# A change to a kernel

A Trainium2 kernel in Tile for eight cores. Each change is traced through the code before it is run; then its result is given, and at the end why.

## The inputs

From the reference program:

~~~python
D_MODEL = 1024
BATCH = 1
SEQ = 2048
DEPTH = 1
CTX_LEN = 256
GRID_W = 64
D_INNER = 2 * D_MODEL
W_POOL = D_INNER // 2
W_SSD = D_INNER - W_POOL
POOL_WINDOWS = (2, 4, 8, 16)
N_POOL_GROUPS = len(POOL_WINDOWS)
POOL_GROUP_W = W_POOL // N_POOL_GROUPS
SSD_HEADDIM = 64
SSD_HEADS = W_SSD // SSD_HEADDIM
SSD_GROUPS = 4
SSD_HEADS_PER_GROUP = SSD_HEADS // SSD_GROUPS
D_STATE = 128
D_CONV = 4
CONV_LEFT = D_CONV // 2
CHUNK = 128
N_DIR = 2
GN = SSD_GROUPS * D_STATE
CONV_DIM = W_SSD + 2 * GN
OFF_POOL_Z = W_POOL
OFF_SSD_Z = 2 * W_POOL
OFF_XBC = 2 * W_POOL + W_SSD
OFF_DT = OFF_XBC + CONV_DIM
PROJ_DIM = OFF_DT + N_DIR * SSD_HEADS
EPS = 1e-6
kernel_name = "hybrid_pool_ssd_prefix_dit_block"
_first_inputs = setup_float32
_narrow_inputs = setup_float32
~~~

The reference program's inputs, by name, type and shape, before any split over the cores:

~~~text
x: bfloat16 [1, 2048, 1024]
c: bfloat16 [1, 1024]
ctx: bfloat16 [1, 256, 1024]
c_ctx: bfloat16 [1024]
norm_w: bfloat16 [1, 1024]
w_ada: bfloat16 [1, 1024, 3072]
b_ada: bfloat16 [1, 3072]
w_in: bfloat16 [1, 1024, 5152]
conv_w: bfloat16 [1, 4, 2048]
conv_b: bfloat16 [1, 2048]
a_log: bfloat16 [1, 2, 16]
dt_bias: bfloat16 [1, 2, 16]
d_skip: bfloat16 [1, 16]
ssd_norm_w: bfloat16 [1, 1024]
pool_w: bfloat16 [1, 4, 256, 256]
pool_scale: bfloat16 [1, 1024]
w_out: bfloat16 [1, 2048, 1024]
final_norm_w: bfloat16 [1024]
~~~

## The kernel

This version passes the check below. Parts that the changes do not touch are left out, as marked.

~~~python
import ml_dtypes
import numpy as np
from concourse import bass, mybir
from concourse.libnrt import PhysicalAddress, get_dma_mask_from_physical, logical_to_physical_core_id
BF = mybir.dt.bfloat16
F32 = mybir.dt.float32
AF = mybir.ActivationFunctionType
OP = mybir.AluOpType
G8 = [list(range(8))]
ALL = ("core_a", "core_b", "hbm")
GRP = ("core_a", "core_b")
EPS = 1e-6
def input_shard_spec():
    return {
        "ctx": (None, ALL, None),
        "w_ada": (None, None, ALL),
        "b_ada": (None, ALL),
        "a_log": (None, None, GRP),
        "dt_bias": (None, None, GRP),
        "d_skip": (None, GRP),
        "pool_w": (None, GRP, None, "hbm"),
        "pool_scale": (None, ALL),
    }
# ... lines 24 to 30 left out
    def box(n, w):
        m = np.zeros((n, n))
        for t in range(n):
            lo, hi = max(t - w // 2, 0), min(t + w - w // 2, n)
            m[lo:hi, t] = 1.0 / (hi - lo)
        return m
# ... lines 37 to 47 left out
def kernel(tc, ins, outs):
    nc = tc.nc
    out = outs[0]
    V, S, P, T = nc.vector, nc.scalar, nc.gpsimd, nc.tensor
# ... lines 52 to 63 left out
    with contextlib.ExitStack() as es:
        big = es.enter_context(tc.tile_pool(name="big", bufs=1))
        sb = es.enter_context(tc.tile_pool(name="sb", bufs=1))
        dr = es.enter_context(tc.tile_pool(name="dr", bufs=1, space=bass.MemoryType.DRAM))
        ps = es.enter_context(tc.tile_pool(name="ps", bufs=1, space=bass.MemoryType.PSUM))
        def mm_ps(name="mm"):
            return ps.tile([128, 512], F32, name=name, tag="mm", bufs=4)
        def tr_ps(name="tr", dt=BF, n=1024):
            return ps.tile([128, n], dt, name=name, tag="tr", bufs=2)
        def sm_ps(name="sm"):
            return ps.tile([128, 512], F32, name=name, tag="sm", bufs=2)
        xc = big.tile([32, 1024], BF, name="xc", offset=130144)
        nc.sync.dma_start(out=xc[:], in_=ins["ctx"][0])
        cb = sb.tile([128, 384], BF, name="cb")
        nc.sync.dma_start(out=cb[:], in_=cb_d[:])
        warm = sb.tile([1, 8], F32, name="warm")
        V.memset(warm[:], 0.0)
        S.activation(warm[:], warm[:], AF.Silu)
        rows1 = big.tile([24, 128], BF, name="rows1", offset=147552)
        rowsb = big.tile([3, 128], BF, name="rowsb", offset=142432)
# ... lines 84 to 87 left out
        xi = [big.tile([128, 1024], BF, name=f"xi{q}", offset=52800 + 2048 * q) for q in range(2)]
        for q in range(2):
            nc.sync.dma_start(out=xi[q][:], in_=x_in[0, bass.ds(pid * 128 + q * 1024, 128), :])
        wada = big.tile([128, 8, 384], BF, name="wada", offset=124000)
# ... lines 92 to 94 left out
        cf = big.tile([128, 384], F32, name="cf", offset=144480)
        wu = big.tile([128, 8, 256], BF, name="wu", offset=115808)
        wx = big.tile([128, 8, 256], BF, name="wx", offset=66560)
        wb = big.tile([128, 8, 128], BF, name="wb", offset=70656)
        wdz = big.tile([128, 8, 264], BF, name="wdz", offset=72704)
        wc = big.tile([128, 8, 128], BF, name="wc", offset=76928)
        wz = big.tile([128, 8, 128], BF, name="wz", offset=78976)
        S.dma_start(out=wx[:], in_=w_k[:, :, bass.ds(g * 256 + 3072, 256)])
        S.dma_start(out=wb[:], in_=w_k[:, :, bass.ds(g * 128 + 4096, 128)])
        dtb_in = sb.tile([1, 8], BF, name="dtb_in")
        nc.sync.dma_start(out=dtb_in[:], in_=ins["dt_bias"][:].rearrange("a d h -> a (d h)"))
        al_in = sb.tile([128, 8], BF, name="al_in")
        nc.sync.dma_start(out=al_in[:], in_=ins["a_log"][:].rearrange("a d h -> (a d h)").partition_broadcast(128))
        dsk_in = sb.tile([128, 4], BF, name="dsk_in")
        nc.sync.dma_start(out=dsk_in[:], in_=ins["d_skip"][0].partition_broadcast(128))
        hmask = sb.tile([128, 2], F32, name="hmask")
        nc.sync.dma_start(out=hmask[:], in_=half_d[bass.ds(half * 128, 128), :])
        nc.sync.dma_start(out=cf[:], in_=cf_d[:])
        wdt32 = big.tile([128, 8, 32], BF, name="wdt32", offset=147040)
        rows2 = big.tile([21, 128], BF, name="rows2", offset=147808)
# ... lines 115 to 119 left out
        P.dma_start(out=rows2[8:12, :], in_=cw[:, bass.ds(g * 128 + 1024, 128)])
        P.dma_start(out=rows2[12:16, :], in_=cw[:, bass.ds(g * 128 + 1536, 128)])
# ... lines 122 to 130 left out
        P.dma_start(out=rows2[20:21, :], in_=ins["pool_scale"][:])
        nwr = sb.tile([128, 256], BF, name="nwr")
# ... lines 133 to 135 left out
        cbr = sb.tile([128, 256], BF, name="cbr")
        V.memset(cbr[:], 0.0)
        P.dma_start(out=cbr[0:1, :], in_=cbias[bass.ds(g * 256, 256)].rearrange("(j p) -> j p", j=1))
        wlin = sb.tile([128, 2, 128], BF, name="wlin")
        ptab = sb.tile([128, 384], BF, name="ptab")
        ones_f = big.tile([128, 128], F32, name="ones_f", offset=146016)
        P.memset(ones_f[:], 1.0)
        ones_b = sb.tile([128, 128], BF, name="ones_b")
        P.memset(ones_b[:], 1.0)
        with tc.manual_schedule(engines={mybir.EngineType.DVE}):
            t1 = tr_ps("t1")
            T.transpose(t1[:, 0:24], rows1[:], ident[0:24, 0:24])
            ss = sb.tile([128, 3], F32, name="ss")
            rs = sb.tile([128, 3], F32, name="rs")
            V.memset(ss[:], 1.0)
            junk = [big.tile([128, 1024], BF, name=f"junk{q}", offset=o) for q, o in ((0, 63040), (1, 140384))]
# ... lines 152 to 155 left out
            cols1 = sb.tile([128, 24], F32, name="cols1")
            V.tensor_copy(cols1[:], t1[:, 0:24])
            silc = sb.tile([128, 2, 8], BF, name="silc")
# ... lines 159 to 169 left out
            hms = big.tile([128, 9, 8, 132], BF, name="hms", offset=148576)
            hcT = big.tile([128, 8, 32], BF, name="hcT", offset=65088)
            xn = [big.tile([128, 1024], BF, name=f"xn{q}", offset=56896 + 2048 * q) for q in range(3)]
            def rsqrt(dst, x, n=2):
                np_, w = x.shape[0], x.shape[1]
                uid[0] += 1
                hx = sb.tile([128, w], F32, name=f"rq_h{uid[0]}", tag=f"rq_h{w}", bufs=2)
                y = sb.tile([128, w], F32, name=f"rq_y{uid[0]}", tag=f"rq_y{w}", bufs=2)
                t = sb.tile([128, w], F32, name=f"rq_t{uid[0]}", tag=f"rq_t{w}", bufs=2)
# ... lines 179 to 200 left out
            colsb = sb.tile([128, 3], F32, name="colsb")
            V.tensor_copy(colsb[:], t3[:, 0:3])
            modo = sb.tile([128, 3, 2], F32, name="modo")
# ... lines 204 to 241 left out
        modv = sb.tile([128, 24, 2], F32, name="modv")
        hmA = big.tile([128, 8, 8, 132], BF, name="hmA", offset=0)
        hmB = big.tile([128, 8, 8, 132], BF, name="hmB", offset=16896)
        hmc = big.tile([128, 8, 8, 32], BF, name="hmc", offset=132192)
# ... lines 246 to 276 left out
        wo = big.tile([128, 16, 1024], BF, name="wo", offset=33792)
        wo_d = ins["w_out"][0].rearrange("(k p) c -> p k c", p=128)
        def other_half():
            P.tensor_copy(hms[:, 8, 0, 131:132], wz[:, 7, 0:1])
            with tc.collective(replica_groups=G8, shared_outs=[hmB[:]], sems=1, stream="in2") as cc:
# ... lines 282 to 287 left out
                cc.wait_inc(cc.sems[0], i3, acquire=[hmB[:]])
            P.tensor_copy(wo[:, 0:16:2, 0:1], hms[:, 8:9, 0, 131:132].broadcast_to([128, 8, 1]))
            for j in range(8):
                nc.sync.dma_start(out=wo[:, j * 2 : j * 2 + 2, :], in_=wo_d[:, j * 2 : j * 2 + 2, :])
        with tc.manual_schedule(engines={mybir.EngineType.DVE, mybir.EngineType.PE, mybir.EngineType.Activation, mybir.EngineType.Pool}):
            sh_b = sb.tile([128, 8, 2], BF, name="sh_b")
            V.tensor_copy(sh_b[:], modv[:, 0:8, :])
            A = sb.tile([128, 2, 8], F32, name="A")
# ... lines 296 to 301 left out
            wctx = big.tile([128, 8, 384], BF, name="wctx", offset=81024)
            wdtc = big.tile([128, 8, 8], BF, name="wdtc", offset=148064)
            wlat = big.tile([128, 8, 904], BF, name="wlat", offset=101344)
# ... lines 305 to 313 left out
            bcol = sb.tile([128, 5, 2], F32, name="bcol")
            def bias_col(js):
                bp = sm_ps("bp")
                for n, j in enumerate(js):
                    for k in range(8):
                        T.matmul(
                            bp[:, 2 * n : 2 * n + 2],
                            wsrc[j][:, k, woff[j] : woff[j] + 128],
                            sh_b[:, k, :],
                            start=(k == 0),
                            stop=(k == 7),
                        )
                V.tensor_copy(bcol[:, js[0] : js[-1] + 1, :], bp[:, 0 : 2 * len(js)])
            bias_col([0, 1, 2])
            grow = sb.tile([128, 1024], BF, name="grow")
            dgs = []
            for k in range(8):
                dg = big.tile([128, 128], BF, name=f"dg{k}", offset=140384 + 256 * k)
                P.tensor_scalar(dg[:], ident, modv[:, 16 + k, 0:1], None, OP.mult)
                dgs.append(dg)
            hmn = big.tile([128, 8, 256], BF, name="hmn", offset=136288)
# ... lines 335 to 345 left out
            brow_zs = big.tile([128, 264], BF, name="brow_zs", offset=142944)
            V.memset(brow_zs[:], 0.0)
            V.tensor_copy(brow_zs[0:1, 8:264], brow_ps[0:1, 16:272])
            dtrow = sb.tile([1, 2, 8], F32, name="dtrow")
# ... lines 350 to 356 left out
            uT = [big.tile([128, 1027], BF, name=f"uT{t}", offset=87296 + 2080 * t) for t in range(4)]
            uTc = [big.tile([128, 259], BF, name=f"uTc{t}", offset=95616 + 544 * t) for t in range(3)]
# ... lines 359 to 374 left out
            for kk in range(2):
                gp = mm_ps("gp")
                for k in range(4):
                    T.matmul(gp[:, k * 128 : k * 128 + 128], ones_b[:], dgs[kk * 4 + k][:], start=True, stop=True)
                S.copy(grow[:, kk * 512 : kk * 512 + 512], gp[:])
            dtb_ps = sm_ps("dtb_ps")
            T.matmul(dtb_ps[:, 0:16], ones_f[0:1, :], dtrow[:].rearrange("p c m -> p (c m)"), start=True, stop=True)
            dtb = sb.tile([128, 2, 8], F32, name="dtb")
            V.tensor_copy(dtb[:], dtb_ps[:, 0:16])
            hal = sb.tile([128, 8, 4], BF, name="hal")
# ... lines 385 to 393 left out
            cols2 = sb.tile([128, 21], F32, name="cols2")
            V.tensor_copy(cols2[:], t2[:, 0:21])
            diag = big.tile([128, 16, 128], BF, name="diag", offset=97248)
# ... lines 397 to 403 left out
            diagd = sb.tile([128, 4, 128], BF, name="diagd")
            dsk = sb.tile([128, 4], F32, name="dsk")
            V.tensor_copy(dsk[:], dsk_in[:])
            mneg = sb.tile([128, 256], BF, name="mneg")
            V.tensor_scalar(mneg[:], cb[:, 128:384], 1e30, -1e30, OP.mult, OP.add)
            a8 = sb.tile([128, 8], F32, name="a8")
            dtv = sb.tile([128, 10, 8], F32, name="dtv")
            zs = sb.tile([128, 8, 256], BF, name="zs")
# ... lines 412 to 434 left out
            def project(q, t):
                pl = mm_ps("pl")
                for k in range(8):
                    T.matmul(
                        pl[:],
                        wlat[:, k, ccols[t] : ccols[t] + 128],
                        hmA[:, 4 * q : 4 * q + 4, k, 0:128],
                        start=(k == 0),
                        stop=(k == 7),
                    )
                return q, t, pl
            def evac(qtp):
                q, t, pl = qtp
                dst = uT[t][:, 2 + 512 * q : 514 + 512 * q]
                if t == 3 or t == 2:
                    S.activation(dst, pl[:], AF.Identity, bias=bcol[:, t, 0:1])
                else:
                    V.tensor_scalar(dst, pl[:], bcol[:, t, 0:1], None, OP.add)
            pls = [project(0, 2), project(0, 3), project(0, 0)]
            dta = sb.tile([128, 10, 8], F32, name="dta")
            e_ = sb.tile([128, 10, 8], F32, name="e_")
            lg = sb.tile([128, 10, 8], F32, name="lg")
            po = sb.tile([128, 10, 8], F32, name="po")
            mk = sb.tile([128, 10, 8], mybir.dt.uint32, name="mk")
            dt = sb.tile([128, 10, 8], F32, name="dt")
            adt = sb.tile([128, 10, 8], F32, name="adt")
# ... lines 461 to 473 left out
            lnd = sb.tile([128, 8, 8], F32, name="lnd")
            acl = sb.tile([128, 8, 8], F32, name="acl")
# ... lines 476 to 482 left out
            ac = sb.tile([128, 20, 8], F32, name="ac")
# ... lines 484 to 489 left out
            acT_ps = ps.tile([128, 512], F32, name="acT_ps", tag="sm", bufs=2)
            T.transpose(acT_ps[0:64, 0:128], ac[:, 2:10, :].rearrange("p c m -> p (c m)"), cf[:, 0:128])
            acT = sb.tile([64, 128], F32, name="acT")
            V.tensor_copy(acT[:], acT_ps[0:64, 0:128])
            eaT = big.tile([64, 128], BF, name="eaT", offset=148192)
            S.activation(eaT[:], acT[:], AF.Exp)
            ea_d = dr.tile([64, 128], BF, name="ea_d")
            nc.sync.dma_start(out=ea_d[:], in_=eaT[:])
            ac_d = dr.tile([64, 128], F32, name="ac_d")
# ... lines 499 to 501 left out
            dcy = sb.tile([128, 10, 8], F32, name="dcy")
            S.activation(dcy[:], tot, AF.Exp)
            tmp = sb.tile([128, 10, 8], F32, name="tmp")
            wst = sb.tile([128, 10, 8], F32, name="wst")
# ... lines 506 to 509 left out
            tots = sb.tile([128, 8, 8], F32, name="tots")
            V.tensor_copy(tots[:, :, 0:4], tot[:, 9:1:-1, 0:4])
            V.tensor_copy(tots[:, :, 4:8], tot[:, 2:10, 4:8])
            aft = sb.tile([128, 9, 8], F32, name="aft")
# ... lines 514 to 517 left out
            wend = sb.tile([128, 8, 8], F32, name="wend")
# ... lines 519 to 540 left out
            SC = [big.tile([128, 2, 8, 128], BF, name=f"SC{i}", offset=sc_o[i]) for i in range(8)]
            ar_o = [132192, 136288, 140384, 144480, 148576, 87296, 91392, 132192]
            segs = {}
            def decay(i, after=None):
                AR = big.tile([128, 8, 128], F32, name=f"AR{i}", offset=ar_o[i])
# ... lines 546 to 556 left out
            def decay_mask(i):
                AR = segs[i]
                av = AR[:].rearrange("p (d h) l -> p d h l", d=2)
                V.tensor_tensor(
                    av,
                    av,
                    mneg[:].rearrange("p (d l) -> p d l", d=2).unsqueeze(2).broadcast_to([128, 2, 4, 128]),
                    OP.add,
                )
            def decay_bias(i):
                AR = segs[i]
                P.tensor_tensor(AR[:], AR[:], acl[:, i, :].unsqueeze(2).broadcast_to([128, 8, 128]), OP.add)
                biased.add(i)
            biased = set()
            def decay_exp(i):
                if i in biased:
                    S.activation(SC[i][:, 0], segs[i][:], AF.Exp)
                    return
                for m in range(8):
                    S.activation(SC[i][:, 0, m, :], segs[i][:, m, :], AF.Exp, bias=acl[:, i, m : m + 1])
            for i in (3, 4, 0, 1, 2):
                decay(i)
            zp = sb.tile([128, 2048], BF, name="zp")
            def nat(a, n):
                return half * (2 * n) + n * a if a < 2 else (1 - half) * (2 * n) + n * (a - 2)
            def zp_block(a):
                src = hmA if a < 2 else hmB
                pz = mm_ps("pzp")
                for k in range(8):
                    T.matmul(
                        pz[:],
                        wlat[:, k, 776:904],
                        src[:, 4 * (a % 2) : 4 * (a % 2) + 4, k, 0:128],
                        start=(k == 0),
                        stop=(k == 7),
                    )
                S.activation(zp[:, bass.ds(nat(a, 512), 512)], pz[:], AF.Identity, bias=bcol[:, 4, 0:1])
            for j in range(7, 12):
                P.tensor_tensor(wo[:, j, :], wo[:, j, :], grow[:], OP.mult)
            def wo_gate(j):
                V.tensor_tensor(wo[:, j, :], wo[:, j, :], grow[:], OP.mult)
            BT = sb.tile([128, 10, 128], BF, name="BT")
            CT = sb.tile([128, 8, 128], BF, name="CT")
            xt = sb.tile([128, 10, 256], BF, name="xt")
            Bt = sb.tile([128, 10, 128], BF, name="Bt")
            def conv_ch(t, src, o, n, dst):
                pv = mm_ps("pv")
                for k in range(4):
                    T.matmul(pv[:, 0:n], diag[:, t * 4 + k, :], src[:, o + k : o + k + n], start=(k == 0), stop=(k == 3))
                S.activation(dst, pv[:, 0:n], AF.Silu, bias=cbcol[t])
            def conv_tok(src, o, i):
                pv = mm_ps("pvt")
                for t in range(2):
                    for k in range(4):
                        T.matmul(
                            pv[:, t * 128 : t * 128 + 128],
                            src[t][:, o + k : o + k + 128],
                            diag[:, t * 4 + k, :],
                            start=(k == 0),
                            stop=False,
                        )
                    T.matmul(
                        pv[:, t * 128 : t * 128 + 128],
                        ones_b[:],
                        cbr[:, t * 128 : t * 128 + 128],
                        start=False,
                        stop=True,
                    )
                S.activation(xt[:, i, :], pv[:, 0:256], AF.Silu)
            hctx = sb.tile([128, 512], F32, name="hctx")
            def weigh(eng, dst, i, w):
                eng.tensor_tensor(
                    dst.rearrange("p (d h c) -> p d h c", d=2, h=4),
                    xt[:, i, :].rearrange("p (h c) -> p h c", h=4).unsqueeze(1).broadcast_to([128, 2, 4, 64]),
                    w.rearrange("p (d h) -> p d h", d=2).unsqueeze(3).broadcast_to([128, 2, 4, 64]),
                    OP.mult,
                )
            xw = [
                big.tile([128, 512], BF, name=f"xw{i}", offset=(160864 + 1024 * i if i < 2 else 152672 + 1024 * (i - 2)))
                for i in range(10)
            ]
            def bcast8(ap):
                return ap.unsqueeze(2).broadcast_to([128, 8, 64])
            def v8(ap):
                return ap.rearrange("p (m c) -> p m c", m=8)
            def bt_rows(i0, n):
                tb = tr_ps("tb")
                for i in range(n):
                    T.transpose(tb[:, i * 128 : i * 128 + 128], BT[:, i0 + i, :], ident)
                S.copy(Bt[:, i0 : i0 + n, :], tb[:, 0 : n * 128])
            def ctx_state(s_):
                pst = sm_ps("pst")
                T.matmul(pst[:, 0:256], Bt[:, s_, :], xw[s_][:, 0:256], start=True, stop=True)
                T.matmul(pst[:, 256:512], Bt[:, 1 - s_, :], xw[1 - s_][:, 256:512], start=True, stop=True)
                if s_ == 0:
                    V.tensor_copy(hctx[:], pst[:])
                else:
                    V.tensor_tensor(v8(hctx[:]), v8(hctx[:]), bcast8(dcx[:]), OP.mult)
                    V.tensor_tensor(hctx[:], hctx[:], pst[:], OP.add)
            dcx = sb.tile([128, 8], F32, name="dcx")
            V.tensor_copy(dcx[:, 0:4], dcy[:, 1, 0:4])
            V.tensor_copy(dcx[:, 4:8], dcy[:, 0, 4:8])
            wsel = sb.tile([128, 8, 4], F32, name="wsel")
            asel = sb.tile([128, 4], F32, name="asel")
            V.tensor_copy(wsel[:], wend[:, :, bass.ds(half * 4, 4)])
            V.tensor_copy(asel[:], aft[:, 8, bass.ds(half * 4, 4)])
            xes = []
            def end_weigh(i):
                xe = big.tile([128, 256], BF, name=f"xe{i}", offset=162912 + 512 * (i % 4))
                V.tensor_tensor(
                    xe[:].rearrange("p (h c) -> p h c", h=4),
                    xt[:, 2 + i, :].rearrange("p (h c) -> p h c", h=4),
                    wsel[:, i, :].unsqueeze(2).broadcast_to([128, 4, 64]),
                    OP.mult,
                )
                xes.append(xe)
            def end_state(i):
                T.matmul(zend[:, 0:256], Bt[:, 2 + i, :], xes[i][:], start=(i == 0), stop=(i == 7))
            conv_ch(2, uTc[2], 0, 256, BT[:, 0:2, :])
            for i in range(2):
                conv_tok(uTc, i * 128, i)
                weigh(V, xw[i][:], i, wst[:, i, :])
            conv_ch(2, uT[2], 0, 512, BT[:, 2:6, :])
            bt_rows(0, 2)
            conv_ch(2, uT[2], 512, 512, BT[:, 6:10, :])
            ctx_state(0)
            conv_ch(3, uT[3], 0, 512, CT[:, 0:4, :])
            ctx_state(1)
            for i in (3, 4, 0):
                decay_mask(i)
                decay_bias(i)
            conv_ch(3, uT[3], 512, 512, CT[:, 4:8, :])
            conv_tok(uT, 0, 2)
            def carry(i):
                P.tensor_tensor(SC[i][:, 1], SC[i][:, 1], CT[:, i : i + 1, :].broadcast_to([128, 8, 128]), OP.mult)
            for i in range(4):
                carry(i)
            zend = mm_ps("zend")
            bt_rows(2, 4)
            for i in range(8):
                if i > 0:
                    conv_tok(uT, i * 128, 2 + i)
                if i == 2:
                    bt_rows(6, 4)
                end_weigh(i)
                if i in (1, 2):
                    decay_mask(i)
                if i >= 2:
                    end_state(i - 2)
            end_state(6)
            end_state(7)
            htmp = sb.tile([128, 256], F32, name="htmp")
            esel = sb.tile([128, 256], BF, name="esel")
            V.tensor_tensor(
                htmp[:, 0:256].rearrange("p (h c) -> p h c", h=4),
                hctx[:, bass.ds(half * 256, 256)].rearrange("p (h c) -> p h c", h=4),
                asel[:].unsqueeze(2).broadcast_to([128, 4, 64]),
                OP.mult,
            )
            V.tensor_tensor(esel[:], htmp[:, 0:256], zend[:, 0:256], OP.add)
            ercv = big.tile([128, 8, 256], BF, name="ercv", offset=97248)
            with tc.collective(replica_groups=G8, shared_outs=[ercv[:]], sems=1, stream="st") as cc:
                inc = cc.remote_dma_broadcast_einops(
                    ercv[:], esel[:], remote_sem=cc.sems[0], repeat="R p f -> S p R f"
                )
                cc.wait_inc(cc.sems[0], inc, acquire=[ercv[:]])
            Gms = []
            def gram(b):
                gps = mm_ps("gps")
                for j in range(4):
                    i = b * 4 + j
                    T.matmul(gps[:, j * 128 : j * 128 + 128], BT[:, 2 + i, :], CT[:, i, :], start=True, stop=True)
                Gm = big.tile([128, 4, 128], BF, name=f"Gm{b}", offset=162912 + 1024 * b)
                S.copy(Gm[:], gps[:])
                for j in range(4):
                    Gms.append(Gm[:, j, :])
            for i in (5, 6):
                decay(i, esel)
            gram(0)
            gram(1)
            wuT = big.tile([128, 2, 1024], BF, name="wuT", offset=119904)
            for cc_ in range(2):
                tw = tr_ps(f"tw{cc_}")
                for k in range(8):
                    T.transpose(
                        tw[:, k * 128 : k * 128 + 128], wu[:, k, cc_ * 128 : cc_ * 128 + 128], ident
                    )
                S.copy(wuT[:, cc_, :], tw[:])
            def masked(i, eng=V):
                eng.tensor_tensor(
                    SC[i][:, 0], SC[i][:, 0], Gms[i].unsqueeze(1).broadcast_to([128, 8, 128]), OP.mult
                )
            wul = big.tile([128, 8, 128], BF, name="wul", offset=160864)
            for kk in range(2):
                wp = mm_ps("wp")
                for k in range(4):
                    for cc_ in range(2):
                        T.matmul(
                            wp[:, k * 128 : k * 128 + 128],
                            wuT[:, cc_, (kk * 4 + k) * 128 : (kk * 4 + k) * 128 + 128],
                            wlin[:, cc_, :],
                            start=(cc_ == 0),
                            stop=(cc_ == 1),
                        )
                V.tensor_tensor(
                    wul[:, kk * 4 : kk * 4 + 4, :],
                    wp[:].rearrange("p (k c) -> p k c", k=4),
                    A[:, 0, kk * 4 : kk * 4 + 4].unsqueeze(2).broadcast_to([128, 4, 128]),
                    OP.mult,
                )
            vA = big.tile([128, 16, 128], BF, name="vA", offset=115808)
            def pool_in(b):
                src, r0 = (hmA if b < 2 else hmB), (b % 2) * 4
                pv = mm_ps("pva")
                for j in range(4):
                    for k in range(8):
                        T.matmul(
                            pv[:, j * 128 : j * 128 + 128],
                            src[:, r0 + j, k, 0:128],
                            wul[:, k, :],
                            start=(k == 0),
                            stop=(k == 7),
                        )
                S.copy(vA[:, b * 4 : b * 4 + 4, :], pv[:])
            for i in (2, 9, 3, 8):
                weigh(V, xw[i][:], i, wst[:, i, :])
            for i in (4, 7, 5, 6):
                weigh(P, xw[i][:], i, wst[:, i, :])
            carry(4)
            carry(5)
            decay_exp(3)
            decay_exp(4)
            pool_in(0)
            decay_exp(0)
            dcp = sb.tile([128, 8, 8], F32, name="dcp")
            V.tensor_copy(dcp[:, :, 0:4], dcy[:, 2:10, 0:4])
            V.tensor_copy(dcp[:, :, 4:8], dcy[:, 9:1:-1, 4:8])
            hb = big.tile([128, 8, 512], BF, name="hb", offset=144480)
            hcur = sb.tile([128, 512], F32, name="hcur0", tag="hcur", bufs=1)
            V.tensor_copy(hcur[:], hctx[:])
            oth = g * 2 + 1 - half
            V.tensor_copy(
                hcur[:].rearrange("p (d c) -> p d c", d=2)[:, bass.ds(1 - half, 1), :],
                ercv[:, bass.ds(oth, 1), :],
            )
            psts = []
            def rec_mm(s_):
                pst = sm_ps("pst")
                T.matmul(pst[:, 0:256], Bt[:, 2 + s_, :], xw[2 + s_][:, 0:256], start=True, stop=True)
                T.matmul(pst[:, 256:512], Bt[:, 9 - s_, :], xw[9 - s_][:, 256:512], start=True, stop=True)
                psts.append(pst)
            def rec_step(s_, hcur):
                V.tensor_copy(hb[:, s_, 0:256], hcur[:, 0:256])
                V.tensor_copy(hb[:, 7 - s_, 256:512], hcur[:, 256:512])
                if s_ == 7:
                    return hcur
                pst = psts[s_]
                if s_ % 3 == 2:
                    hnew = sb.tile([128, 512], F32, name=f"hcur{s_ + 1}", tag="hcur", bufs=1)
                else:
                    hnew = big.tile([128, 512], F32, name=f"hcur{s_ + 1}", offset=119904 + 2048 * (s_ % 3))
                V.tensor_tensor(v8(hnew[:]), v8(hcur[:]), bcast8(dcp[:, s_, :]), OP.mult)
                V.tensor_tensor(hnew[:], hnew[:], pst[:], OP.add)
                return hnew
            def pool_rows(b):
                for half_, dst in ((0, rb), (1, nv)):
                    pr = mm_ps("pr")
                    for j in range(4):
                        T.matmul(
                            pr[:, j * 128 : j * 128 + 128],
                            vA[:, b * 4 + j, :],
                            ptab[:, half_ * 128 : half_ * 128 + 128],
                            start=True,
                            stop=True,
                        )
                    o = dst[:, :, bass.ds(nat(b, 8), 8)].rearrange("p c r -> p r c")
                    i_ = pr[:].rearrange("p (r c) -> p r c", r=8)
                    if half_ == 0:
                        V.tensor_copy(o, i_)
                    else:
                        S.copy(o, i_)
            def pool_cols(b8):
                tb = tr_ps("tbp")
                for b in range(8):
                    c0 = (b8 * 8 + b) * 4
                    T.transpose(
                        tb[:, b * 128 : b * 128 + 128],
                        rb[:, c0 : c0 + 4, :].rearrange("p c r -> p (c r)"),
                        ident,
                    )
                V.tensor_copy(tB[:, b8 * 8 : b8 * 8 + 8, :], tb[:])
            def pool_out(a):
                pf = mm_ps("pf")
                for b in range(4):
                    c0 = a * 16 + b * 4
                    T.matmul(
                        pf[:, b * 128 : b * 128 + 128],
                        ident,
                        nv[:, c0 : c0 + 4, :].rearrange("p c r -> p (c r)"),
                        start=True,
                        stop=False,
                    )
                    T.matmul(
                        pf[:, b * 128 : b * 128 + 128], tB[:, a * 4 + b, :], ptab[:, 256:384], start=False, stop=True
                    )
                for h in range(2):
                    V.scalar_tensor_tensor(
                        psnd[:].rearrange("p q s (h t) -> p h t q s", h=2)[:, h, a * 16 : a * 16 + 16],
                        pf[:].rearrange("p (c r) -> p c r", c=16)[:, :, h * 16 : h * 16 + 16].rearrange(
                            "p c (q s) -> p c q s", q=2
                        ),
                        cols2[:, 20:21],
                        zp[:].rearrange("p (h q s c) -> p h c q s", h=2, q=2, c=64)[:, h, a * 16 : a * 16 + 16],
                        OP.mult,
                        OP.mult,
                    )
            def pool_exchange():
                with tc.collective(replica_groups=G8, shared_outs=[prcv[:]], sems=1, stream="po") as cc:
                    inc = cc.remote_dma_broadcast_einops(
                        prcv[:], psnd[:], remote_sem=cc.sems[0], rearrange="R p q S t -> S p q R t"
                    )
                    cc.wait_inc(cc.sems[0], inc, acquire=[prcv[:]])
            gss, gts, pys = [None, None], [None] * 8, {}
            def ssd_chunk(i):
                q, j = i // 4, i % 4
                if j == 0:
                    gss[q] = sb.tile([128, 2, 4], F32, name="gs", tag="gs", bufs=2)
                py = sm_ps("py")
                for h in range(4):
                    o_ = py[:, h * 64 : h * 64 + 64]
                    xh = xt[:, 2 + i, h * 64 : h * 64 + 64]
                    T.matmul(o_, diagd[:, h, :], xh, start=True, stop=False)
                    for d in range(2):
                        m = d * 4 + h
                        T.matmul(o_, SC[i][:, 0, m, :], xh, start=False, stop=False)
                        T.matmul(o_, SC[i][:, 1, m, :], hb[:, i, m * 64 : m * 64 + 64], start=False, stop=(d == 1))
                pys[i] = py
            def ssd_gate(i):
                q, j = i // 4, i % 4
                py = pys[i]
                gt = big.tile([128, 256], BF, name=f"gt{i}", offset=(31232 if q == 0 else 136288) + 512 * j)
                V.tensor_tensor(gt[:], py[:, 0:256], zs[:, i, :], OP.mult)
                jg = big.tile([128, 256], BF, name=f"jg{i}", offset=33280)
                S.activation(jg[:], gt[:], AF.Square, scale=1.0 / 16.0, accum_out=gss[q][:, 0, j : j + 1])
                gts[i] = gt
            def ssd_norm(q):
                gs = gss[q]
                V.tensor_scalar(gs[:, 0, :], gs[:, 0, :], EPS, None, OP.add)
                rsqrt(gs[:, 1, :], gs[:, 0, :])
                for j in range(4):
                    gt = gts[q * 4 + j]
                    V.scalar_tensor_tensor(gt[:], gt[:], gs[:, 1, j : j + 1], nwr[:], OP.mult, OP.mult)
            def ssd_send(q):
                snd = big.tile([128, 2, 8, 64], BF, name=f"snd{q}", offset=12288 + 2048 * q)
                rcv = big.tile([128, 2, 8, 64], BF, name=f"rcv{q}", offset=160864 + 2048 * q)
                for j in range(4):
                    gt = gts[q * 4 + j]
                    tg = tr_ps("tg")
                    for t in range(2):
                        T.transpose(tg[:, t * 128 : t * 128 + 128], gt[:, t * 128 : t * 128 + 128], ident)
                    S.copy(
                        snd[:, :, 2 * j : 2 * j + 2, :].rearrange("p c s t -> p c (s t)"),
                        tg[:, 0:256].rearrange("p (c l) -> p c l", c=2),
                    )
                with tc.collective(replica_groups=G8, shared_outs=[rcv[:]], sems=1, stream=f"ss{q}") as cc:
                    inc = cc.remote_dma_broadcast_einops(
                        rcv[:], snd[:], remote_sem=cc.sems[0], rearrange="R p c S t -> S p c R t"
                    )
                    cc.wait_inc(cc.sems[0], inc, acquire=[rcv[:]])
                return rcv
            accs = {}
            def out_pool(q, n):
                po_ = mm_ps("po")
                T.matmul(po_[:], ident, xo[q][:, n * 512 : n * 512 + 512], start=True, stop=False)
                for r in range(8):
                    T.matmul(po_[:], prcv[:, q, r, :], wo[:, r, n * 512 : n * 512 + 512], start=False, stop=False)
                accs[q, n] = po_
            def out_ssd(q, n, rcv, fs, jk):
                po_ = accs[q, n]
                pn = rcv[:].rearrange("p c r t -> p c (r t)")
                for gg in range(4):
                    for c in range(2):
                        T.matmul(
                            po_[:],
                            pn[:, c, gg * 128 : gg * 128 + 128],
                            wo[:, 8 + gg * 2 + c, n * 512 : n * 512 + 512],
                            start=False,
                            stop=(gg == 3 and c == 1),
                        )
                S.activation(
                    jk[:, n * 512 : n * 512 + 512], po_[:], AF.Square, scale=1.0 / 32.0, accum_out=fs[:, n : n + 1]
                )
            def finish(q, rcv):
                jk = big.tile([128, 1024], BF, name=f"jk{q}", offset=140384)
                ots = [
                    big.tile([128, 512], BF, name=f"ot{q}{n}", offset=(142432, 138336)[q] + 1024 * n) for n in range(2)
                ]
                fs = sb.tile([128, 2], F32, name=f"fs{q}")
                fr = sb.tile([128, 2], F32, name=f"fr{q}")
                for n in range(2):
                    out_ssd(q, n, rcv, fs, jk)
                V.scalar_tensor_tensor(fr[:, 0:1], fs[:, 0:1], EPS, fs[:, 1:2], OP.add, OP.add)
                rsqrt(fr[:, 1:2], fr[:, 0:1])
                for n in range(2):
                    V.scalar_tensor_tensor(
                        ots[n][:], accs[q, n][:], fr[:, 1:2], fw[:, n * 512 : n * 512 + 512], OP.mult, OP.mult
                    )
                return ots
            def collect(q, ots):
                ogs = [
                    big.tile([128, 8, 512], BF, name=f"og{q}{n}", offset=(66560, 144480)[q] + 8192 * n) for n in range(2)
                ]
                with tc.collective(
                    replica_groups=G8, shared_outs=[ogs[0][:], ogs[1][:]], sems=2, stream=f"out{q}"
                ) as cc:
                    for arm in tc.SwitchCoreId([mybir.EngineType.Pool]):
                        base = arm.logical - arm.logical % 8
                        r = arm.logical % 8
                        ph = logical_to_physical_core_id(base, arm.node_id_4, trn_type="TRN2")
                        pa = PhysicalAddress.from_phys(ph, node_id=arm.node_id_4)
                        for n in range(2):
                            cc.remote_dma(
                                ogs[n][:, r, :],
                                ots[n][:],
                                remote_sem=cc.sems[n],
                                pid=pa.pnc,
                                routing_id=pa.rid,
                                dma_engine_mask=get_dma_mask_from_physical(arm.pa.phys, ph),
                            )
                        if r == 0:
                            m = sum(
                                bin(
                                    get_dma_mask_from_physical(
                                        logical_to_physical_core_id(base + k, arm.node_id_4, trn_type="TRN2"), ph
                                    )
                                ).count("1")
                                for k in range(8)
                            )
                            for n in range(2):
                                cc.wait_inc(cc.sems[n], m, acquire=[ogs[n][:]])
                o_v = out[0].rearrange("(h q r t) d -> h q t r d", h=2, q=2, r=8)
                with tc.If(pid == 0):
                    for n in range(2):
                        for h in range(2):
                            nc.sync.dma_start(
                                out=o_v[h, q, :, :, n * 512 : n * 512 + 512], in_=ogs[n][h * 64 : h * 64 + 64, :, :]
                            )
            decay(7)
            rec_mm(0)
            rec_mm(1)
            zp_block(0)
            hcur = rec_step(0, hcur)
            wo_gate(0)
            decay_exp(1)
            rec_mm(2)
            zp_block(1)
            hcur = rec_step(1, hcur)
            wo_gate(1)
            carry(6)
            decay_exp(2)
            rec_mm(3)
            pool_in(1)
            decay_mask(5)
            hcur = rec_step(2, hcur)
            wo_gate(2)
            carry(7)
            decay_mask(6)
            rec_mm(4)
            pool_in(2)
            hcur = rec_step(3, hcur)
            wo_gate(3)
            masked(3, P)
            decay_exp(5)
            rec_mm(5)
            zp_block(2)
            decay_mask(7)
            hcur = rec_step(4, hcur)
            masked(4, P)
            rec_mm(6)
            decay_exp(6)
            pool_in(3)
            decay_exp(7)
            hcur = rec_step(5, hcur)
            masked(1)
            zp_block(3)
            hcur = rec_step(6, hcur)
            hcur = rec_step(7, hcur)
            masked(0)
            masked(2)
            for j in range(4, 7):
                P.tensor_tensor(wo[:, j, :], wo[:, j, :], grow[:], OP.mult)
            rb = big.tile([128, 64, 32], BF, name="rb", offset=0)
            nv = big.tile([128, 64, 32], BF, name="nv", offset=4096)
            tB = big.tile([128, 16, 128], BF, name="tB", offset=8192)
            psnd = big.tile([128, 2, 8, 128], BF, name="psnd", offset=16896)
            prcv = big.tile([128, 2, 8, 128], BF, name="prcv", offset=20992)
            xo = [big.tile([128, 1024], BF, name=f"xo{q}", offset=25088 + 2048 * q) for q in range(2)]
            for q in range(2):
                for h in range(2):
                    nc.sync.dma_start(
                        out=xo[q][h * 64 : h * 64 + 64, :],
                        in_=x_in[0, bass.ds(pid * 64 + (h * 1024 + q * 512), 64), :],
                    )
            fw = big.tile([128, 1024], BF, name="fw", offset=29184)
            nc.sync.dma_start(out=fw[:], in_=ins["final_norm_w"][:].partition_broadcast(128))
            for b in range(4):
                pool_rows(b)
            S.activation(zp[:], zp[:], AF.Silu)
            ssd_chunk(0)
            ssd_gate(0)
            ssd_chunk(1)
            ssd_gate(1)
            masked(5, P)
            masked(6, P)
            masked(7, P)
            pool_cols(0)
            pool_cols(1)
            ssd_chunk(2)
            ssd_gate(2)
            pool_out(0)
            pool_out(1)
            ssd_chunk(3)
            ssd_gate(3)
            pool_out(2)
            pool_out(3)
            pool_exchange()
            for j in range(12, 16):
                P.tensor_tensor(wo[:, j, :], wo[:, j, :], grow[:], OP.mult)
            ssd_norm(0)
            ssd_chunk(4)
            ssd_chunk(5)
            out_pool(0, 0)
            r0 = ssd_send(0)
            ssd_gate(4)
            ssd_gate(5)
            ssd_chunk(6)
            ssd_gate(6)
            ssd_chunk(7)
            ssd_gate(7)
            out_pool(0, 1)
            ssd_norm(1)
            o0 = finish(0, r0)
            r1 = ssd_send(1)
            out_pool(1, 0)
            collect(0, o0)
            out_pool(1, 1)
            o1 = finish(1, r1)
            collect(1, o1)
~~~

## The check

Each version is built for the chip and then run in the instruction-level simulator with its race detector on. The run must end, and the outputs must be finite and agree with the reference within bounds. A version can fail by a data race, a semaphore race, a deadlock, NaN or inf, wrong values, a read of memory that it has not written, or a refusal by the build. The simulator fills memory that was never written with NaN and refuses most reads of bytes that still belong to an earlier tile. Tile gives a tile its slot at its first write; tiles of one tag take their slots in the order in which the code first writes them, while other ready work may be reordered; a deadlock over slots is found when the kernel is built.

## Change 1, to the kernel above

~~~diff
--- before.py
+++ after.py
@@ -806,9 +806,11 @@
                 T.matmul(pst[:, 256:512], Bt[:, 9 - s_, :], xw[9 - s_][:, 256:512], start=True, stop=True)
                 psts.append(pst)
             def rec_step(s_, hcur):
-                V.tensor_copy(hb[:, s_, 0:256], hcur[:, 0:256])
-                V.tensor_copy(hb[:, 7 - s_, 256:512], hcur[:, 256:512])
+                def keep():
+                    V.tensor_copy(hb[:, s_, 0:256], hcur[:, 0:256])
+                    V.tensor_copy(hb[:, 7 - s_, 256:512], hcur[:, 256:512])
                 if s_ == 7:
+                    keep()
                     return hcur
                 pst = psts[s_]
                 if s_ % 3 == 2:
@@ -817,6 +819,7 @@
                     hnew = big.tile([128, 512], F32, name=f"hcur{s_ + 1}", offset=119904 + 2048 * (s_ % 3))
                 V.tensor_tensor(v8(hnew[:]), v8(hcur[:]), bcast8(dcp[:, s_, :]), OP.mult)
                 V.tensor_tensor(hnew[:], hnew[:], pst[:], OP.add)
+                keep()
                 return hnew
             def pool_rows(b):
                 for half_, dst in ((0, rb), (1, nv)):
@@ -1018,18 +1021,15 @@
             pool_in(1)
             decay_mask(5)
             hcur = rec_step(2, hcur)
-            wo_gate(2)
             carry(7)
             decay_mask(6)
             rec_mm(4)
             pool_in(2)
             hcur = rec_step(3, hcur)
-            wo_gate(3)
             masked(3, P)
             decay_exp(5)
             rec_mm(5)
             zp_block(2)
-            decay_mask(7)
             hcur = rec_step(4, hcur)
             masked(4, P)
             rec_mm(6)
@@ -1037,6 +1037,7 @@
             pool_in(3)
             decay_exp(7)
             hcur = rec_step(5, hcur)
+            decay_mask(7)
             masked(1)
             zp_block(3)
             hcur = rec_step(6, hcur)
@@ -1069,6 +1070,8 @@
             masked(5, P)
             masked(6, P)
             masked(7, P)
+            for j in range(2, 4):
+                P.tensor_tensor(wo[:, j, :], wo[:, j, :], grow[:], OP.mult)
             pool_cols(0)
             pool_cols(1)
             ssd_chunk(2)
~~~

### Trace

1. The hunks in order:
   - `rec_step`: the two copies into `hb` move into `keep()`, called after `hnew` is formed (first when `s_ == 7`).
   - `wo_gate(2)` and `wo_gate(3)` leave the DVE stream.
   - `decay_mask(7)` leaves the place after `zp_block(2)` and returns after `rec_step(5, hcur)`, touching `AR7`.
   - Pool gains `wo[:, j, :] *= grow` for j = 2, 3, after `masked(7, P)`.

2. Does `keep()` read a state already overwritten? `hcur` inside it is the parameter of that call and is not rebound; the new tile is named `hnew`.
   - s_=0: reads `hcur0` (tag `hcur`), writes `hcur1` at 119904.
   - s_=1: reads 119904, writes `hcur2` at 121952.
   - s_=2: reads 121952, writes `hcur3` in the one tag slot, where `hcur0` had its last read in call 0.
   - s_=5: reads `hcur5` at 121952, writes `hcur6` in the tag slot, after `hcur3` was last read in call 3.
   - s_=6: reads the tag slot, writes `hcur7` at 119904.
   - s_=7: only keeps.

   Each tile is 512 × 4 = 2048 bytes, so 119904 and 121952 do not overlap, and `vA` ends at 115808 + 4096 = 119904. The old tile is never the new one.

3. Can the later copies cycle with the single `hcur` slot? At s_=2 the slot needs the reads of `hcur0`, all issued in call 0, including its `keep()`. DVE is listed in `manual_schedule`, so those reads precede the allocation. No cycle arises. `hb` rows s_ and 7 - s_ are all written by call 7, before `ssd_chunk(0)` reads them.

4. Are rows 2 and 3 of `wo` gated exactly once? The printed loops give 0, 1 by `wo_gate`; 2, 3 by the new loop; 4..6, 7..11 and 12..15 by Pool. Each occurs once. The operands are SBUF bf16 tiles, legal on Pool; `grow` comes from `S.copy(grow..., gp[:])` well before. The first reader is `out_pool(0, 0)` with `wo[:, r, ...]`, traced later, so Tile sees the write before the read. The new Pool work sits between `masked(7, P)` and the 12..15 loop. Its inputs are `wo` and `grow`, neither dependent on the later pooling, so no wait points back.

5. What does `decay_exp(7)` now consume? `decay_bias` runs only for 3, 4, 0, so 7 is not in `biased`, and the loop issues eight activations: `S.activation(SC[i][:, 0, m, :], segs[i][:, m, :], AF.Exp, bias=acl[:, i, m : m + 1])`. Before the change, `decay_mask(7)` preceded them in code. Now the order is `pool_in(3)`, `decay_exp(7)`, `rec_step(5)`, `decay_mask(7)`. The reads of `AR7` come first, and the mask's write becomes a write after read that Tile orders behind them. No race arises, but the mask reaches `AR7` too late.

6. Does another printed line apply the mask to chunk 7? `mneg` holds 0 or -1e30, from `1e30, -1e30, OP.mult, OP.add`. `gram` copies `gps` unmasked into `Gm`, and `masked(7, P)` only multiplies `SC[7][:, 0]` by `Gms[7]`. No printed line reads `AR7` after the late mask. `decay` is partly left out; the separate `decay_mask` for every chunk is the printed mask step. So both triangles of all eight heads reach `ssd_chunk(7)`.

7. Does the late write hit another tile? `AR7` spans 132192 to 136288; `gt4` starts at 136288. There is no overlap, and `AR0` at the same offset was read by `decay_exp(0)` earlier.

8. What size are the unmasked entries? The masked triangle holds the exponent with opposite sign: a sum of dt·|A| over up to 127 tokens, plus the log of dt. Fp32 and bf16 exp overflow near 88.7, reached when dt·|A| averages about 0.7 per token. With 16 heads in two directions over eight cores, a head of that decay is likely, though the input values are not printed. An infinity times a `Gms[7]` entry is an infinity of either sign, or NaN at zero; the matmul adds over 128 rows and NaN follows. With weaker decay everywhere the result would be finite and wrong.

9. The recurrence and the gating moves hold. The misplaced `decay_mask(7)` is certain on every schedule: chunk 7 loses its causal mask. The forecast is overflow to inf and NaN on the way, with finite wrong values as the alternative if the decays are mild.

Verdict before the run: it produces NaN or inf (chance of passing: 3 in 100).

### Result

The version produced NaN or inf.

~~~text
concourse.bass_interp.WorkerFailure: Worker process crashed during simulation: 1 (exit code 1), 2 (exit code 1), 3 (exit code 1), 4 (exit code 1), 5 (exit code 1), 6 (exit code 1), 7 (exit code 1), 8 (exit code 1)
Worker 1 raised bass_rust.NonfiniteError: dt.float32@AR7_1279_set+256:[[1024, 128], [1, 128]]_acted has 6265 nonfinite elements, 38.238525390625%
(The other workers' errors are in this exception's `raised`, and on stderr.)
~~~

## Trying a fix

Steps 5 and 8 found it. In AR7+256:[[1024, 128], [1, 128]], offset 256 = 2·128 marks m = 2 of `decay_exp(7)`; 6265 of 16384 is 38.24%, within a triangle's 8128. Moving the exponential behind the late mask keeps that move; the others' errors are not printed.

~~~diff
--- before.py
+++ after.py
@@ -1036,7 +1036,7 @@
             decay_exp(6)
             pool_in(3)
-            decay_exp(7)
             hcur = rec_step(5, hcur)
             decay_mask(7)
+            decay_exp(7)
             masked(1)
             zp_block(3)
~~~

The eight activations now read AR7 after the mask, so the excluded triangle gives exp(-1e30) = 0. ScalarE waits there for DVE, whose `rec_step(5)` needs only `rec_mm(5)`, traced earlier; `pool_in(3)` is copied out before the wait, so no cycle forms. `masked(7, P)` still follows. No bytes are added. The remaining risk is a second fault in the `hb` or `wo` moves that the first hid, which the recount does not show. Chance of passing: 93 in 100.

The patched version passed the check.

The run confirms that mask before exponential closes the fault and that the moves of `keep()` and rows 2 and 3 of `wo` pass beside it, though no run tested them alone; nothing ran on a chip. The patch cures and keeps the late mask, but `decay_exp(7)` no longer precedes `rec_step(5, hcur)`. Restoring the mask after `zp_block(2)` would undo that move. "needs only `rec_mm(5)`" is false: `hcur5` and `dcp` are read too.

## Why change 1 failed

A mask added in place after the tile's only later reader has no effect. This comes from the code: Tile takes dependencies from the written order, so it keeps an exponential ahead of its own mask. Before the change, `decay_mask(7)` after `zp_block(2)` protected these lines.

On a chip (not run) the harm would be real: no printed line masks `SC[7]` later, `masked(7, P)` only multiplies by the unmasked `Gms[7]`, and `ssd_chunk(7)` feeds the result to the output.

The trace in hindsight. Step 5 decided it by listing `decay_exp(7)` ahead of `decay_mask(7)`, and step 6 showed that no other printed line masks chunk 7. Both findings hold.

Step 6 miscounts in "all eight heads": by `m = d * 4 + h` the eight slots are four heads in two directions. Recounted: the two `hcur` offsets, 119904 and 121952, are 2048 bytes apart; `AR7` ends at 132192 + 4096 = 136288; and 88.7 / 127 is about 0.7.

Step 8 rested on a guess about the decay, "a head of that decay is likely", since the input values and parts of `decay` are not printed. The message settles that doubt in favour of overflow. It also shows that the run ended at the exponential, before the multiplication and matmul through which step 8 carried the infinity to NaN. The patched version passed with the other moves in place, which agrees with steps 2 to 4.

To carry over. When a change moves an in-place write, such as a mask, or a reader of its tile within an unrolled schedule, check for each chunk index that the write still stands before every read that needs its result, because a tracked dependency keeps the written order even when that order is wrong.
